# A change to a kernel

A Trainium2 kernel in Tile for eight cores. Each change is traced through the code before it is run; then its result is given, and at the end why.

## The inputs

From the reference program:

~~~python
D_MODEL = 1024
BATCH = 1
SEQ = 512
DEPTH = 1
ATTN_HEADS = 8
HEAD_DIM = 64
ATTN_WIDTH = ATTN_HEADS * HEAD_DIM
CONV_WIDTH = D_MODEL - ATTN_WIDTH
CONV_KERNEL = 31
D_FF = 2816
FFN_KERNEL = 3
BLOCK_Q = 128
IN_WIDTH = 3 * ATTN_WIDTH + 2 * CONV_WIDTH
EPS = 1e-6
MIX_WIDTH = D_MODEL
HG_HEADS = 4
HG_DK = 128
HG_DV = 128
HG_KEY_WIDTH = HG_HEADS * HG_DK
HG_VAL_WIDTH = HG_HEADS * HG_DV
HG_CHUNK = 64
ATT_HEADS = 8
ATT_KV_HEADS = 2
ATT_GROUP = ATT_HEADS // ATT_KV_HEADS
ATT_HD = 64
ATT_Q_WIDTH = ATT_HEADS * ATT_HD
ATT_KV_WIDTH = ATT_KV_HEADS * ATT_HD
WINDOW = 128
ATT_BLOCK = 128
HG_COLS = 2 * HG_KEY_WIDTH + 2 * HG_VAL_WIDTH
ATT_COLS = ATT_Q_WIDTH + 2 * ATT_KV_WIDTH
IN_COLS = HG_COLS + ATT_COLS
CONV_W = 3
_drawn_inputs = setup_float32
def setup_float32(seed=0):
    out = dict(first_inputs(seed))
    for name, value in second_inputs(seed + 1).items():
        if name != "x":
            out[name + "_2"] = value
    return out
def setup_float32(seed=0):
    import zlib
    import numpy as np
    out = dict(_drawn_inputs(seed))
    spreads = {}
    factors = {'norm1_g': 3.983,
     'q_norm_g': 8.0,
     'k_norm_g': 8.0,
     'conv_dw_b': 4.268,
     'conv_ln_g': 5.813,
     'conv_ln_b': 8.0,
     'norm2_g': 4.181,
     'ffn_dw_b': 8.0,
     'norm_mix_w_2': 3.323,
     'b_attn_2': 47.008,
     'hg_norm_w_2': 18.988,
     'sinks_2': 64.0,
     'norm_ffn_w_2': 12.406,
     'conv_b_2': 17.893,
     'final_norm_w_2': 22.957}
    for name, (base, spread) in spreads.items():
        noise = np.random.default_rng([zlib.crc32(name.encode()), seed]).standard_normal(out[name].shape)
        drawn = base * np.exp(spread * noise) if base else spread * noise
        out[name] = __import__('jax').numpy.asarray(drawn.astype(out[name].dtype))
    for name, factor in factors.items():
        out[name] = (out[name] * factor).astype(out[name].dtype)
    return out
def setup_inputs():
    return {k: jnp.asarray(v).astype(jnp.bfloat16) for k, v in setup_float32(0).items()}
~~~

## The kernel

This version passes the check below. Parts that the changes do not touch are left out, as marked.

~~~python
from contextlib import ExitStack
import concourse.bass as bass
from concourse import mybir
BF = mybir.dt.bfloat16
F32 = mybir.dt.float32
HF = mybir.dt.float16
ALU = mybir.AluOpType
ACTF = mybir.ActivationFunctionType
AX = mybir.AxisListType
ENG = mybir.EngineType
GROUPS = [list(range(8))]
EPS = 1e-6
NEG = -1.0e9
ALL8 = ("core_a", "core_b", "hbm")
TW = (128, 128, 96)
LO = slice(0, 64)
HI = slice(64, 128)
# ... lines 18 to 38 left out
def _body(tc, ins, outs):
# ... lines 40 to 42 left out
    vec = nc.vector
    pool = nc.gpsimd
    mm = nc.tensor.matmul
# ... lines 46 to 50 left out
    def all_gather(*pairs):
        exchange(*pairs, repeat="R p f -> S p R f")
    def all_to_all(dst, src):
        exchange((dst, src), rearrange="R p S f -> S p R f")
    def after(dma, ins):
        tc.add_manual_dep(dma.ins, ins.ins.name,
                          mybir.DependencyInfo(mybir.DependencyClass.Sync, mybir.DependencyReason.DATA), reason="weights behind the exchange")
# ... lines 58 to 64 left out
    ):
        def bank(name):
            return pm.tile([128, 512], F32, name=name, tag="mm")
        def small(name):
            return pq.tile([128, 512], F32, name=name, tag="sm")
        def tbank(name, dt):
            return ptp.tile([128, 1024], dt, name=name, tag="tp")
        ph1 = ExitStack()
        w1 = ph1.enter_context(tc.sbuf_pool(name="w1", bufs=1))
        x_sb = w1.tile([128, 4, 1024], BF, name="x_sb")
        xv = ins["x"][0].rearrange("(t p) d -> p t d", p=128)
        for t in range(4):
            nc.sync.dma_start(out=x_sb[:, t, :], in_=xv[:, t, :])
        pid = nc.sync.partition_id()
        rg = pid // 2
        cg = pid % 2
        kv = pid // 4
        nc.scalar.preload_act_table_set("natural_log_exp_and_others")
        vta = cst.tile([128, 128], BF, name="vta")
        vec.memset(vta[:], 0.0)
        vtb = cst.tile([128, 128], BF, name="vtb")
        vec.memset(vtb[:], 0.0)
# ... lines 87 to 90 left out
        qd(out=vta[0:8, :], in_=rows(ins["norm1_g"][0]))
        qd(out=vta[8:9, 0:64], in_=ins["q_norm_g"][:, :])
        qd(out=vta[8:9, 64:128], in_=ins["k_norm_g"][:, :])
        qd(out=vta[10:26, 0:64], in_=ins["conv_dw_w"][0, 0:31:2, :])
        qd(out=vta[10:25, 64:128], in_=ins["conv_dw_w"][0, 1:31:2, :])
        win = wts.tile([128, 8, 320], BF, name="win")
        for i, off in enumerate((1536, 2048, 0, 512, 1024)):
            nc.sync.dma_start(
                out=win[:, :, i * 64:(i + 1) * 64],
# ... lines 100 to 112 stand in the diff
            sp(out=rowc(r), in_=twice(ins[nm][:, :]))
        xo = wk.tile([128, 512], BF, name="xo")
        sp(out=xo[:], in_=ins["x"][0][bass.ds(rg * 128, 128), half])
# ... lines 116 to 128 stand in the diff
            sp(out=vtb[base + 9:base + 11, :], in_=ins[bn][0, 0:256].rearrange("(j p) -> j p", p=128))
            sp(out=vtb[base + 11:base + 12, 0:96], in_=ins[bn][:, 256:352])
        sp(out=vtb[72:74, :], in_=ins["lb_logits_2"][:, :])
        sp(out=vtb[74:75, 64:128], in_=ins["hg_norm_w_2"][:, :])
        sp(out=vtb[75:76, 0:64], in_=ins["b_attn_2"][:, bass.ds(pid * 64, 64)])
        sp(out=vtb[75:76, 64:128], in_=ins["b_attn_2"][:, bass.ds(kv * 64 + 512, 64)])
        bv = cst.tile([1, 64], BF, name="bv")
# ... lines 136 to 141 stand in the diff
                           fill=1.0, base=0, channel_multiplier=1)
        mhalf = cst.tile([128, 4], F32, name="mhalf")
        pool.memset(mhalf[:], -0.5)
        wz = cst.tile([128, 512], BF, name="wz")
        vec.memset(wz[:], 0.0)
        onesf = cst.tile([128, 128], F32, name="onesf")
        vec.memset(onesf[:], 1.0)
        ones = cst.tile([128, 128], BF, name="ones")
        vec.memset(ones[:], 1.0)
        bd = cst.tile([128, 128], BF, name="bd")
        vec.memset(bd[:], 0.0)
        vec.memset(bd[LO, 0:64], 1.0)
        vec.memset(bd[HI, 64:128], 1.0)
        hind = cst.tile([128, 2], F32, name="hind")
        vec.memset(hind[:], 0.0)
        vec.memset(hind[LO, 0:1], 1.0)
        vec.memset(hind[HI, 1:2], 1.0)
        eps_t = cst.tile([128, 1], F32, name="eps_t")
        vec.memset(eps_t[:], EPS)
        ident = cst.tile([128, 128], BF, name="ident")
        vec.tensor_copy(ident[:], identf[:])
        identh = cst.tile([128, 128], HF, name="identh")
        vec.tensor_copy(identh[:], identf[:])
        idst = cst.tile([128, 64], F32, name="idst")
        vec.tensor_copy(idst[LO, :], identf[LO, 0:64])
        vec.tensor_copy(idst[HI, :], identf[HI, 64:128])
        zer = cst.tile([128, 512], F32, name="zer")
        vec.memset(zer[:], 0.0)
        cpad = w1.tile([128, 544], HF, name="cpad")
        vec.memset(cpad[:], 0.0)
        msk1 = cst.tile([128, 128], BF, name="msk1")
# ... lines 173 to 175 left out
        msk2 = cst.tile([128, 256], BF, name="msk2")
        pool.memset(msk2[:], 0.0)
        pool.affine_select(out=msk2[:, 0:128], in_=msk2[:, 0:128], pattern=[[1, 128]], compare_op=ALU.is_gt,
                           fill=NEG, base=0, channel_multiplier=-1)
        pool.affine_select(out=msk2[:, 128:256], in_=msk2[:, 128:256], pattern=[[-1, 128]], compare_op=ALU.is_ge,
                           fill=NEG, base=0, channel_multiplier=1)
        tri = cst.tile([128, 128], F32, name="tri")
        pool.memset(tri[:], 1.0)
        pool.affine_select(out=tri[:], in_=tri[:], pattern=[[1, 128]], compare_op=ALU.is_ge,
# ... lines 185 to 197 stand in the diff
        act(junk2[:], x_sb[:, 0, :], ACTF.Square, accum_out=ssq[:, 0:1])
        act(junk2[:], x_sb[:, 1, :], ACTF.Square, accum_out=ssq[:, 1:2])
        act(junk2[:], x_sb[:, 3, :], ACTF.Square, accum_out=ssq[:, 3:4])
        vec.scalar_tensor_tensor(junk[:], x_sb[:, 2, :], 1.0, x_sb[:, 2, :], ALU.mult, ALU.mult, accum_out=ssq[:, 2:3])
        vec.tensor_copy(va[:], tpa[:, 0:128])
        def rsqrt(o, i, scale):
            act(o, i, ACTF.Ln, scale=scale, bias=eps_t[:])
            act(o, o, ACTF.Exp, scale=-0.5)
        def spread(cols, name, src=None):
            n = cols.shape[1]
            dg = wk.tile([128, n, 128], F32, name=name + "_dg", tag="dg", bufs=2)
            vec.tensor_tensor(dg[:], identf[:].unsqueeze(1).broadcast_to([128, n, 128]),
                              cols.unsqueeze(2).broadcast_to([128, n, 128]), ALU.mult)
            return dg[:].rearrange("p t r -> p (t r)")
        xg = w1.tile([128, 8, 512], HF, name="xg")
        ab_ps = bank("ab_ps")
        rstd1 = w1.tile([128, 4], F32, name="rstd1")
# ... lines 215 to 236 stand in the diff
                           va[:, 10:26].unsqueeze(2).broadcast_to([128, 16, 64]), ALU.mult)
        def row_rstd(ss, name):
            r = wk.tile([128, 4], F32, name=name)
            pool.tensor_scalar(r[:], ss, 1.0 / 1024, EPS, ALU.mult, ALU.add)
            pool.tensor_tensor(r[:], r[:], mhalf[:], ALU.pow)
            return r
        qk_ps = bank("qk_ps")
        for k in range(8):
            mm(qk_ps[:], lhsT=win[:, k, 128:256], rhs=xg[:, k, :], start=(k == 0), stop=(k == 7))
        ab = w1.tile([128, 512], F32, name="ab")
        vec.tensor_tensor(ab[:], ab_ps[:], rb1[:], ALU.mult)
        def sigmoid_exp(o, i):
            act(o, i, ACTF.Exp, scale=-1.0)
            act(o, o, ACTF.Ln, bias=1.0)
            act(o, o, ACTF.Exp, scale=-1.0)
        sgb = w1.tile([64, 512], F32, name="sgb")
        sigmoid_exp(sgb[:], ab[HI, :])
        qk = w1.tile([128, 512], F32, name="qk")
        vec.tensor_tensor(qk[:], qk_ps[:], rb1[:], ALU.mult)
        vec.tensor_tensor(cpad[LO, 30:542], ab[LO, :], sgb[:], ALU.mult)
        vec.tensor_copy(cpad[HI, 29:541], cpad[LO, 30:542])
        v_ps = bank("v_ps")
        for t in range(4):
            for k in range(8):
                mm(v_ps[:, t * 64:(t + 1) * 64], lhsT=xg[:, k, t * 128:(t + 1) * 128],
                   rhs=win[:, k, 256:320], start=(k == 0), stop=(k == 7))
        qks = w1.tile([128, 512], BF, name="qks")
        act(qks[:], qk[:], ACTF.Square)
        qss = small("qss")
        mm(qss[:], lhsT=bd[:], rhs=qks[:], start=True, stop=True)
# ... lines 267 to 278 left out
        vc = cst.tile([128, 3], F32, name="vc")
# ... lines 280 to 287 left out
        cvo = w1.tile([128, 256], F32, name="cvo")
        act(cvo[:], cv_ps[:, 0:256], ACTF.Identity, bias=vc[:, 0:1])
        csq = w1.tile([128, 256], F32, name="csq")
        pool.tensor_tensor(csq[:], cvo[:], cvo[:], ALU.mult)
        zs = {}
        def z_block(i):
            w = 128 * (i + 1)
            z = bank("z")
            mm(z[:, 0:w], lhsT=qT[:, i * 128:(i + 1) * 128], rhs=kT[:, 0:w], start=True, stop=False)
            mm(z[:, w - 128:w], lhsT=ident[:], rhs=msk1[:], start=False, stop=True)
            zs[i] = z
        aws = {}
        def sb_scan(i):
            w = 128 * (i + 1)
            sg = w1.tile([128, 512], F32, name="sg", tag="sg", bufs=2)
            act(sg[:, 0:w], zs[i][:, 0:w], ACTF.Sigmoid, scale=-0.125)
            pr = w1.tile([128, 513], F32, name="pr", tag="pr", bufs=3)
            pool.memset(pr[:, w:w + 1], 1.0)
            vec.tensor_tensor_scan(pr[:, 0:w][:, ::-1], sg[:, 0:w][:, ::-1], zer[:, 0:w], 1.0, ALU.mult, ALU.add)
            prs[i] = pr
        def sb_diff(i, eng):
            w = 128 * (i + 1)
            aws[i] = aw = w1.tile([128, 512], HF, name="aw", tag="aw", bufs=3)
            eng.tensor_tensor(aw[:, 0:w], prs[i][:, 1:w + 1], prs[i][:, 0:w], ALU.subtract)
        prs = {}
        at_ps = bank("at_ps")
        def av_block(i):
            w = 128 * (i + 1)
            tp = tbank("tpw", HF)
            for j in range(i + 1):
# ... lines 318 to 323 stand in the diff
        z_block(3)
        st_ps = small("st_ps")
        for c in range(2):
            mm(st_ps[:, c:4:2], lhsT=cvo[:, c * 128:(c + 1) * 128], rhs=hind[:], start=True, stop=True)
            mm(st_ps[:, 4 + c:8:2], lhsT=csq[:, c * 128:(c + 1) * 128], rhs=hind[:], start=True, stop=True)
        st = w1.tile([128, 8], F32, name="st")
        vec.tensor_copy(st[:], st_ps[:, 0:8])
        st_all = w1.tile([128, 8, 8], F32, name="st_all")
        all_gather((st_all[:], st[:]))
        sb_scan(3)
        sb_diff(3, pool)
        z_block(2)
        sb_scan(2)
# ... lines 337 to 351 stand in the diff
        vec.tensor_tensor(msq[:], ms[:, 4:8], msq[:], ALU.subtract)
        vec.tensor_scalar(msq[:], msq[:], 0.0, EPS, ALU.max, ALU.add)
        lrs = w1.tile([128, 4], F32, name="lrs")
# ... lines 355 to 362 stand in the diff
            for h in range(2):
# ... lines 364 to 384 stand in the diff
        act(p1[LO, :, 0, :], a4, ACTF.Copy)
        for h in range(2):
# ... lines 387 to 394 stand in the diff
        all_to_all(mx[:], pay1[:])
        def scaled(xt, gcol, name):
            t = wk.tile([128, 4, 128], F32, name=name, tag="xresg", bufs=2)
# ... lines 398 to 403 stand in the diff
        def residual(bk, res, resg, gcol, name, dt, final=False):
            xn = wk.tile([128, 4, 128], F32, name=name, tag="xres", bufs=3)
            sq = wk.tile([128, 4, 128], BF, name=name + "_sq", tag="n_sq")
            ss = small(name + "_ss")
            pays, evs = [], []
            for h in range(2):
                pays.append(wk.tile([128, 128 + h], F32, name=name + "_p%d" % h, tag="n_p%d" % h))
                evs.append(wk.tile([128, 8, 128 + h], F32, name=name + "_e%d" % h, tag="n_e%d" % h, bufs=2))
            p16 = [t[:].bitcast(dt) for t in pays]
            def pay(h):
                for k in range(2):
                    vec.scalar_tensor_tensor(p16[h][:, k * 128:(k + 1) * 128], bk[h][:, k * 128:(k + 1) * 128],
                                             vb[:, gcol + 2 * h + k:gcol + 2 * h + k + 1], resg[:, 2 * h + k, :], ALU.mult, ALU.add)
            def plain(h):
                vec.tensor_tensor(xn[:, 2 * h:2 * h + 2, :], bk[h][:, 0:256].rearrange("p (k t) -> p k t", k=2), res[:, 2 * h:2 * h + 2, :], ALU.add)
# ... lines 419 to 424 stand in the diff
            pay(1)
            vec.tensor_copy(pays[1][:, 128:129], ss[:, 0:1])
            all_gather((evs[0][:], pays[0][:]), (evs[1][:], pays[1][:]))
            return xn, [t[:].bitcast(dt) for t in evs], evs[1][:, :, 128]
        def row_sums(sv, name):
            s4 = wk.tile([128, 4], F32, name=name + "_s4")
            vec.tensor_tensor(s4[:], sv[:, 0:8:2], sv[:, 1:8:2], ALU.add)
            return row_rstd(s4[:], name + "_rs")
        def hblk(evs, n):
            h, c, k = n // 4, (n // 2) % 2, n % 2
            return c * 4 + h * 2 + k, evs[h][:, c:8:2, k * 128:(k + 1) * 128]
        marks_op = {}
        def out_proj(w, m, name):
            bk = []
            for h in range(2):
                ps = bank(name + "_ps")
                for d in range(2):
                    for r in range(8):
                        c = (2 * h + d) * 128
                        i = mm(ps[:, d * 128:(d + 1) * 128], lhsT=w[:, r, c:c + 128], rhs=m[:, r, :], start=(r == 0), stop=(r == 7))
# ... lines 445 to 460 stand in the diff
            def gate_a(j, ps):
                w = TW[j]
                gs[j] = g = wk.tile([128, 514], F32, name=name + "_g", tag="ffn_g", bufs=3)
                pool.memset(g[:, 0:2], 0.0)
                vec.tensor_tensor(g[0:w, 2:514], ps, rb[0:w, :], ALU.mult)
                as_[j] = a0 = wk.tile([128, 512], F32, name=name + "_a0", tag="ffn_a", bufs=3)
                act(a0[0:w], g[0:w, 2:514], ACTF.Identity, scale=tapc(j, 2), bias=vb[0:w, vbase + 9 + j:vbase + 10 + j])
            def gate_b(j):
                w = TW[j]
                g, a0 = gs[j], as_[j]
                vec.scalar_tensor_tensor(a0[0:w], g[0:w, 1:513], tapc(j, 1), a0[0:w], ALU.mult, ALU.add)
                vec.scalar_tensor_tensor(a0[0:w], g[0:w, 0:512], tapc(j, 0), a0[0:w], ALU.mult, ALU.add)
                s = wk.tile([128, 512], F32, name=name + "_s", tag="ffn_s", bufs=2)
                act(s[0:w], a0[0:w], ACTF.Silu)
                s2 = wk.tile([128, 512], F32, name=name + "_s2", tag="ffn_s2", bufs=3)
                pool.tensor_tensor(s2[0:w], s[0:w], rb[0:w, :], ALU.mult)
                s2s[j] = s2
            def val(j, ps):
                w = TW[j]
                pay = wk.tile([128, 8, 128], dt, name=name + "_pay%d" % j, tag="f_pay%d" % j)
                pv = pay[0:w].rearrange("p (r s) t -> p r s t", s=2)
                r4 = lambda a: a.rearrange("p (r t) -> p r t", r=4)
                vec.tensor_tensor(pv[:, :, 0, :], r4(ps), r4(s2s[j][0:w]), ALU.mult)
                vec.tensor_copy(pv[:, :, 1, :], pv[:, :, 0, :])
                rc = wk.tile([128, 8, 128], dt, name=name + "_rc%d" % j, tag="f_rc%d" % j)
# ... lines 486 to 500 stand in the diff
            gate_a(2, g2)
            gate_b(1)
            gate_b(2)
            val(0, u0)
            u1 = up(480, 128, "_u1")
            val(1, u1)
            u2 = up(608, 96, "_u2")
            val(2, u2)
            bk = [bank(name + "_d%d" % h) for h in range(2)]
            def down(j, h, first, last):
                w = TW[j]
                for r in range(8):
                    for d in range(2):
                        c = (2 * h + d) * 128
                        mm(bk[h][:, d * 128:(d + 1) * 128], lhsT=wd[0:w, r, j, c:c + 128], rhs=rcs[j][0:w, r, :],
                           start=(first and r == 0 and d == 0), stop=(last and r == 7 and d == 1), skip_group_check=True)
            for j in range(3):
                for h in range(2):
                    down(j, h, j == 0, j == 2)
            return bk, marks
        bk1 = out_proj(wout, mx, "x1")
# ... lines 522 to 528 stand in the diff
                           (448, rg * 128 - cg * 64 + 1088, 64), (512, pid * 64 + 1024, 64),
                           (576, kv * 64 + 2688, 64), (0, rg * 128, 128), (384, pid * 64 + 1536, 64)):
            after(sp(out=win2[:, :, lo:lo + n], in_=w2[:, bass.ds(off, n)].rearrange("(k p) c -> p k c", p=128)), mk1["up"])
        x2, e2, sums2 = residual(bkf, x1, x1g, 4, "x2", HF)
        _dump("x2", x2[:])
        ph2 = ExitStack()
        w2p = ph2.enter_context(tc.sbuf_pool(name="w2p", bufs=1, reuse_waits="tile"))
        def f32t(name, shape=(128, 512)):
            return w2p.tile(list(shape), F32, name=name)
        nc.scalar.preload_act_table_set("natural_log_exp_and_others")
        lbd = f32t("lbd", (128, 1))
        pool.tensor_tensor(lbd[:], vb[:, 72:73], vb[:, 73:74], ALU.subtract)
# ... lines 541 to 543 left out
        pool.tensor_scalar(oml[:], lb[:], -1.0, 1.0, ALU.mult, ALU.add)
        nml = f32t("nml", (128, 1))
        pool.tensor_scalar(nml[:], oml[:], -1.0, None, ALU.mult)
        sink = f32t("sink", (128, 1))
        pool.tensor_copy(sink[:], sink_b[:])
        qb8 = f32t("qb8", (128, 1))
        pool.tensor_scalar(qb8[:], vb[:, 75:76], 0.125, None, ALU.mult)
        vbl = w2p.tile([128, 4, 2, 128], HF, name="vbl")
        pool.memset(vbl[:], 0.0)
        ge = f32t("ge", (128, 8))
        pool.memset(ge[:], 0.0)
        bvp = small("bvp")
# ... lines 556 to 561 stand in the diff
                b, h = hblk(e2, s)
                marks[lo] = mm(ps.rearrange("p (r t) -> p r t", r=4), lhsT=win2[:, b, lo:lo + n], rhs=h, start=(s == 0), stop=(s == 7))
        hf_ps = bank("hf_ps")
        qk2_ps = bank("qk2_ps")
        proj2(128, 128, hf_ps[:], range(4))
        proj2(256, 128, qk2_ps[:], range(4))
        proj2(128, 128, hf_ps[:], range(4, 8))
        s42 = f32t("s42", (128, 4))
        vec.tensor_tensor(s42[:], sums2[:, 0:8:2], sums2[:, 1:8:2], ALU.add)
        rs2 = f32t("rs2", (128, 4))
        rsqrt(rs2[:], s42[:], 1.0 / 1024)
        rbd2 = spread(rs2[:], "m")
        rb2ps = small("rb2ps")
        mm(rb2ps[:], lhsT=onesf[:], rhs=rbd2, start=True, stop=True)
        proj2(256, 128, qk2_ps[:], range(4, 8))
        rb2 = f32t("rb2")
        act(rb2[:], rb2ps[:], ACTF.Copy)
        hfs = f32t("hfs")
        vec.tensor_tensor(hfs[:], hf_ps[:], rb2[:], ALU.mult)
# ... lines 581 to 583 left out
        vec.tensor_tensor(qks2[:], qk2_ps[:], rb2[:], ALU.mult)
        lnf = f32t("lnf")
        act(lnf[:], sf[:], ACTF.Ln, scale=oml[:], bias=lb[:])
        kk = f32t("kk")
        pool.tensor_scalar(kk[:], sf[:], nml[:], oml[:], ALU.mult, ALU.add)
        q2 = w2p.tile([64, 512], HF, name="q2")
        vec.tensor_scalar(q2[:], qks2[LO, :], 0.125, qb8[LO, :], ALU.mult, ALU.add)
        k2 = w2p.tile([64, 512], HF, name="k2")
        vec.tensor_scalar(k2[:], qks2[HI, :], vb[HI, 75:76], None, ALU.add)
        vn = w2p.tile([128, 4, 192], HF, name="vn")
# ... lines 594 to 599 stand in the diff
                   rhs=win2[:, c * 4 + h * 2 + k, 448:640], start=(s == 0), stop=(s == 7))
        for t in range(4):
            act(vn[:, t, :], vcol(t), ACTF.Copy, scale=rs2[:, t:t + 1])
        pool.tensor_tensor(vn[:, :, 128:192], vn[:, :, 128:192], bvb[:].unsqueeze(1).broadcast_to([128, 4, 64]), ALU.add)
# ... lines 604 to 621 stand in the diff
        bcf = bc[:].rearrange("p i l -> p (i l)")
        en = f32t("en")
        act(en[:], bcf, ACTF.Exp, scale=-1.0)
        ep = f32t("ep")
        act(ep[:], bcf, ACTF.Exp)
        gd = f32t("gd", (128, 7))
        pool.tensor_tensor(gd[:], cb[:, 1:8, 31], cb[:, 0:7, 31], ALU.subtract)
        act(ge[:, 0:7], gd[:], ACTF.Exp)
        ger = f32t("ger", (128, 64, 8))
# ... lines 631 to 643 stand in the diff
        for t in range(4):
# ... lines 645 to 654 stand in the diff
        for h in range(2):
            hv = hu[h][:].rearrange("p (v i) -> p i v", i=8)
            for t in range(4):
                mm(hv[:, 2 * t:2 * t + 2, :], lhsT=kn[:, t, :], rhs=vbl[:, t, :, h * 64:(h + 1) * 64], start=True, stop=True)
# ... lines 659 to 679 stand in the diff
            for i in (2 * t, 2 * t + 1):
                if i:
                    mm(o_ps[:, i * 64:(i + 1) * 64], lhsT=T[:, :, i - 1], rhs=qt[:, i * 64:(i + 1) * 64], start=False, stop=(i == 2 * t + 1))
        osq = w2p.tile([128, 512], BF, name="osq")
        act(osq[:], o_ps[:], ACTF.Square)
        pb = w2p.tile([128, 4, 256], HF, name="pb")
# ... lines 686 to 697 stand in the diff
        pT = w2p.tile([128, 1024], HF, name="pT")
        vec.tensor_copy(pT[:, 128:512], tp2[:, 128:512])
        vec.tensor_copy(pT[:, 512:1024], tp2[:, 512:1024])
        a2_ps = bank("a2_ps")
        for i in range(4):
            lo = 0 if i else 128
            for c in range(lo, 256, 128):
                mm(a2_ps[LO, i * 128:(i + 1) * 128], lhsT=vn[:, i - 1 + c // 128, 128:192], rhs=pT[:, i * 256 + c:i * 256 + c + 128],
# ... lines 706 to 719 stand in the diff
        wo2 = ins["w_out_2"][0]
        first = marks[256]
        after(sp(out=wout2[HI, :, :], in_=wo2[0:512, half].rearrange("(r p) c -> p r c", p=64)), first)
        after(sp(out=wout2[LO, :, :], in_=wo2[512:1024, half].rearrange("(r p) c -> p r c", p=64)), first)
        wup2 = wts.tile([128, 8, 704], BF, name="wup2", tag="wup")
        for i, nm_ in enumerate(("w_gate_2", "w_up_2")):
            after(sp(out=wup2[:, :, i * 352:(i + 1) * 352], in_=ins[nm_][0].rearrange("(k p) c -> p k c", p=128)), first)
        wdown2 = wts.tile([128, 8, 3, 512], BF, name="wdown2", tag="wdown")
        for j in range(3):
            load_down(wdown2, ins["w_down_2"][0], j, first)
        m2 = wk.tile([128, 8, 128], BF, name="m2")
        all_to_all(m2[:], pay2[:])
        x2g = scaled(x2, 8, "x2g")
        nc.scalar.preload_act_table_set("silu_and_others")
        warm(6)
        bk3 = out_proj(wout2, m2, "x3")
        x3, e3, sums3 = residual(bk3, x2, x2g, 8, "x3", BF)
        _dump("x3", x3[:])
        x3g = scaled(x3, 12, "x3g")
        bk4, _ = ffn(e3, sums3, wup2, wdown2, 60, "f2", BF)
        x4 = wk.tile([128, 4, 128], F32, name="x4", tag="xres", bufs=3)
# ... lines 741 to 769 stand in the diff
                else:
                    act(yo[:, 2 * r:2 * r + 2, :], y16[:, 2 * r:2 * r + 2, 0:256], ACTF.Copy, scale=rsf[:, r:r + 1])
            for c in range(2):
                sp(out=ov[h, :, :, c, :], in_=yo[:, c:8:2, :])
~~~

## The check

Each version is built for the chip and then run in the instruction-level simulator with its race detector on. The run must end, and the outputs must be finite and agree with the reference within bounds. A version can fail by a data race, a semaphore race, a deadlock, NaN or inf, wrong values, a read of memory that it has not written, or a refusal by the build. The simulator fills memory that was never written with NaN and refuses most reads of bytes that still belong to an earlier tile. Tile gives a tile its slot at its first write; tiles of one tag take their slots in the order in which the code first writes them, while other ready work may be reordered; a deadlock over slots is found when the kernel is built.

## Change 1, to the kernel above

~~~diff
--- before.py
+++ after.py
@@ -100,13 +100,6 @@
                 in_=ins["w_in"][0, :, bass.ds(pid * 64 + off, 64)].rearrange("(k p) c -> p k c", p=128))
         sp = nc.sync.dma_start
         half = bass.ds(cg * 512, 512)
-        wout = wts.tile([128, 8, 512], BF, name="wout", tag="wout")
-        sp(out=wout[LO, :, :], in_=ins["w_out"][0][0:512, half].rearrange("(r p) c -> p r c", p=64))
-        sp(out=wout[HI, :, :], in_=ins["w_out"][0][512:1024, half].rearrange("(r p) c -> p r c", p=64))
-        wup = wts.tile([128, 8, 704], BF, name="wup", tag="wup")
-        for i in range(2):
-            sp(out=wup[:, :, i * 352:(i + 1) * 352],
-               in_=ins["w_up"][0, :, bass.ds(pid * 352 + i * 2816, 352)].rearrange("(k p) c -> p k c", p=128))
         vtc = cst.tile([3, 128], BF, name="vtc")
         rowc = lambda r: vtc[r:r + 1, :].rearrange("o (h c) -> o h c", h=2)
         for r, nm in enumerate(("conv_dw_b", "conv_ln_g", "conv_ln_b")):
@@ -116,13 +109,6 @@
         for i, nm in enumerate(("norm2_g", "norm_mix_w_2", "norm_ffn_w_2")):
             sp(out=vtb[4 * i:4 * i + 4, :], in_=rows(ins[nm][0][half]))
         sp(out=vtb[12:16, :], in_=rows(ins["final_norm_w_2"][half]))
-        def load_down(t, src, j, gate):
-            w = TW[j]
-            d = sp(out=t[0:w, :, j, :], in_=src[:, half].rearrange("(r q) c -> q r c", q=352)[j * 128:j * 128 + w, :, :])
-            if gate is not None:
-                after(d, gate)
-        wdown = wts.tile([128, 8, 3, 512], BF, name="wdown", tag="wdown")
-        load_down(wdown, ins["w_down"][0], 0, None)
         for base, wn, bn in ((48, "ffn_dw_w", "ffn_dw_b"), (60, "conv_w_2", "conv_b_2")):
             for j, w in enumerate(TW):
                 sp(out=vtb[base + 3 * j:base + 3 * j + 3, 0:w], in_=ins[wn][0, :, j * 128:j * 128 + w])
@@ -136,6 +122,19 @@
         sp(out=bv[:], in_=ins["b_attn_2"][:, bass.ds(kv * 64 + 640, 64)])
         sink_b = cst.tile([128, 1], BF, name="sink_b")
         sp(out=sink_b[:], in_=ins["sinks_2"][0:1, 0:1].broadcast_to([128, 1]))
+        wout = wts.tile([128, 8, 512], BF, name="wout", tag="wout")
+        sp(out=wout[LO, :, :], in_=ins["w_out"][0][0:512, half].rearrange("(r p) c -> p r c", p=64))
+        sp(out=wout[HI, :, :], in_=ins["w_out"][0][512:1024, half].rearrange("(r p) c -> p r c", p=64))
+        wup = wts.tile([128, 8, 704], BF, name="wup", tag="wup")
+        for i in range(2):
+            sp(out=wup[:, :, i * 352:(i + 1) * 352],
+               in_=ins["w_up"][0, :, bass.ds(pid * 352 + i * 2816, 352)].rearrange("(k p) c -> p k c", p=128))
+        def load_down(t, src, j, gate):
+            w = TW[j]
+            d = sp(out=t[0:w, :, j, :], in_=src[:, half].rearrange("(r q) c -> q r c", q=352)[j * 128:j * 128 + w, :, :])
+            if gate is not None:
+                after(d, gate)
+        wdown = wts.tile([128, 8, 3, 512], BF, name="wdown", tag="wdown")
         identf = cst.tile([128, 128], F32, name="identf")
         pool.memset(identf[:], 0.0)
         pool.affine_select(out=identf[:], in_=identf[:], pattern=[[-1, 128]], compare_op=ALU.not_equal,
@@ -185,13 +184,21 @@
                            fill=0.0, base=0, channel_multiplier=-1)
         pool.memset(tri[LO, 64:128], 0.0)
         def warm(n):
-            ps = tbank("warm", BF)[:].bitcast(F32)
+            ps = small("warm")
             for _ in range(n):
-                mm(ps[:, 0:512], lhsT=wz[:, 0:128], rhs=wz[:], start=True, stop=True)
+                mm(ps[:], lhsT=wz[:, 0:128], rhs=wz[:], start=True, stop=True)
         warm(15)
         va = cst.tile([128, 128], F32, name="va")
-        tpa = tbank("tpa", BF)
+        tpa = small("tpa")[:].bitcast(BF)
+        tpx = {}
+        def x_transpose(k):
+            tpx[k] = tp = (tbank("tpx", BF)[:] if k % 3 == 0 else bank("tpx")[:].bitcast(BF))
+            for t in range(4):
+                nc.tensor.transpose(tp[:, t * 128:(t + 1) * 128], x_sb[:, t, k * 128:(k + 1) * 128], ident[:])
+        x_transpose(0)
+        x_transpose(1)
         nc.tensor.transpose(tpa[:, 0:128], vta[:], ident[:])
+        x_transpose(2)
         ssq = w1.tile([128, 4], F32, name="ssq")
         junk = w1.tile([128, 1024], BF, name="junk", tag="sg", bufs=2)
         junk2 = w1.tile([128, 1024], BF, name="junk2", tag="sg", bufs=2)
@@ -215,22 +222,20 @@
         rbp = small("rbp")
         rb1 = w1.tile([128, 512], F32, name="rb1")
         for k in range(8):
-            tp = tbank("tpx", BF)
-            for t in range(4):
-                nc.tensor.transpose(tp[:, t * 128:(t + 1) * 128], x_sb[:, t, k * 128:(k + 1) * 128], ident[:])
+            tp = tpx[k]
             if k == 1:
                 rsqrt(rstd1[:], ssq[:], 1.0 / 1024)
             if k % 3 == 1:
                 act(xg[:, k, :], tp[:, 0:512], ACTF.Copy, scale=va[:, k:k + 1])
             else:
                 vec.tensor_scalar(xg[:, k, :], tp[:, 0:512], va[:, k:k + 1], None, ALU.mult)
-            if k:
-                mm(ab_ps[:], lhsT=win[:, k - 1, 0:128], rhs=xg[:, k - 1, :], start=(k == 1), stop=False)
-            if k == 3:
+            if k + 3 < 8:
+                x_transpose(k + 3)
+            mm(ab_ps[:], lhsT=win[:, k, 0:128], rhs=xg[:, k, :], start=(k == 0), stop=(k == 7))
+            if k == 1:
                 rbd = spread(rstd1[:], "rb1")
             if k == 5:
                 mm(rbp[:], lhsT=onesf[:], rhs=rbd, start=True, stop=True)
-        mm(ab_ps[:], lhsT=win[:, 7, 0:128], rhs=xg[:, 7, :], start=False, stop=True)
         act(rb1[:], rbp[:], ACTF.Copy)
         cdg = w1.tile([128, 16, 64], BF, name="cdg")
         pool.tensor_tensor(cdg[:], idst[:].unsqueeze(1).broadcast_to([128, 16, 64]),
@@ -318,6 +323,7 @@
                 nc.tensor.transpose(tp[:, j * 128:(j + 1) * 128], aws[i][:, j * 128:(j + 1) * 128], identh[:])
             awT = w1.tile([128, 512], HF, name="awT", tag="awT", bufs=2)
             act(awT[:, 0:w], tp[:, 0:w], ACTF.Copy)
+            warm(1)
             for j in range(i + 1):
                 mm(at_ps[LO, i * 128:(i + 1) * 128], lhsT=v1[:, j, :], rhs=awT[:, j * 128:(j + 1) * 128],
                    start=(j == 0), stop=(j == i))
@@ -337,15 +343,11 @@
         sb_diff(2, pool)
         z_block(1)
         sb_scan(1)
-        vb = cst.tile([128, 128], F32, name="vb")
-        tpb = tbank("tpb", BF)
-        nc.tensor.transpose(tpb[:, 0:128], vtb[:], ident[:])
-        act(vb[:], tpb[:, 0:128], ACTF.Copy)
         z_block(0)
         ms = w1.tile([128, 8], F32, name="ms")
         got_stats = vec.tensor_reduce(ms[:], st_all[:].rearrange("p r c -> p c r"), axis=AX.X, op=ALU.add)
+        load_down(wdown, ins["w_down"][0], 0, got_stats)
         load_down(wdown, ins["w_down"][0], 1, got_stats)
-        load_down(wdown, ins["w_down"][0], 2, got_stats)
         msq = w1.tile([128, 4], F32, name="msq")
         vec.tensor_scalar(ms[:], ms[:], 1.0 / 512, None, ALU.mult)
         vec.tensor_tensor(msq[:], ms[:, 0:4], ms[:, 0:4], ALU.mult)
@@ -355,8 +357,6 @@
         pool.tensor_tensor(lrs[:], msq[:], mhalf[:], ALU.pow)
         lgm = spread(ms[:, 0:4], "lgm")
         sb_diff(1, vec)
-        sb_scan(0)
-        sb_diff(0, vec)
         av_block(3)
         ln_ps = bank("ln_ps")
         def ln_spread(s, lg):
@@ -364,21 +364,18 @@
                 mm(ln_ps[h * 64:h * 64 + 64, s * 256:(s + 1) * 256], lhsT=onesf[:, 0:64], rhs=lg[:, h * 256:(h + 1) * 256], start=True, stop=True)
         ln_spread(0, lgm)
         lgr = spread(lrs[:], "lgr")
+        sb_scan(0)
+        sb_diff(0, vec)
         av_block(2)
         ln_spread(1, lgr)
         av_block(1)
-        xoT = wk.tile([128, 4, 128], F32, name="xoT", tag="xres", bufs=3)
-        tpo = tbank("tpo", BF)
-        for k in range(4):
-            nc.tensor.transpose(tpo[:, k * 128:(k + 1) * 128], xo[:, k * 128:(k + 1) * 128], ident[:])
-        act(xoT[:].rearrange("p k t -> p (k t)"), tpo[:, 0:512], ACTF.Copy)
         av_block(0)
         lx = w1.tile([128, 256], F32, name="lx")
         vec.tensor_tensor(lx[:], cvo[:], ln_ps[:, 0:256], ALU.subtract)
         vec.tensor_tensor(lx[:], lx[:], ln_ps[:, 256:512], ALU.mult)
+        sgc = w1.tile([128, 256], F32, name="sgc")
+        act(sgc[:], lx[:], ACTF.Sigmoid, scale=vc[:, 1:2], bias=vc[:, 2:3])
         vec.tensor_scalar(lx[:], lx[:], vc[:, 1:2], vc[:, 2:3], ALU.mult, ALU.add)
-        sgc = w1.tile([128, 256], F32, name="sgc")
-        act(sgc[:], lx[:], ACTF.Sigmoid)
         pay1 = wk.tile([128, 8, 128], HF, name="pay1")
         p1 = pay1[:].rearrange("p (r s) t -> p r s t", s=2)
         a4 = at_ps[LO, :].rearrange("p (r t) -> p r t", r=4)
@@ -387,8 +384,7 @@
             p = slice(h * 64, h * 64 + 64)
             vec.tensor_tensor(p1[HI, 2 * h:2 * h + 2, 0, :], lx[p].rearrange("p (r t) -> p r t", r=2),
                               sgc[p].rearrange("p (r t) -> p r t", r=2), ALU.mult)
-        vec.tensor_copy(p1[LO, :, 1, :], p1[LO, :, 0, :])
-        vec.tensor_copy(p1[HI, :, 1, :], p1[HI, :, 0, :])
+        vec.tensor_copy(p1[:, :, 1, :], p1[:, :, 0, :])
         _dump("pay1", pay1[:])
         ph1.close()
         mx = wk.tile([128, 8, 128], HF, name="mx1")
@@ -398,6 +394,15 @@
             for k in range(4):
                 act(t[:, k, :], xt[:, k, :], ACTF.Copy, scale=vb[:, gcol + k:gcol + k + 1])
             return t
+        vb = cst.tile([128, 128], F32, name="vb")
+        tpb = tbank("tpb", BF)
+        nc.tensor.transpose(tpb[:, 0:128], vtb[:], ident[:])
+        act(vb[:], tpb[:, 0:128], ACTF.Copy)
+        xoT = wk.tile([128, 4, 128], F32, name="xoT", tag="xres", bufs=3)
+        tpo = tbank("tpo", BF)
+        for k in range(4):
+            nc.tensor.transpose(tpo[:, k * 128:(k + 1) * 128], xo[:, k * 128:(k + 1) * 128], ident[:])
+        act(xoT[:].rearrange("p k t -> p (k t)"), tpo[:, 0:512], ACTF.Copy)
         xog = scaled(xoT, 0, "xog")
         nc.scalar.preload_act_table_set("silu_and_others")
         warm(6)
@@ -419,6 +424,7 @@
                 act(sq[:, 2 * h:2 * h + 2, :], xn[:, 2 * h:2 * h + 2, :], ACTF.Square)
                 for k in range(2):
                     mm(ss[:, 0:1], lhsT=sq[:, 2 * h + k, :], rhs=ones[:, 0:1], start=(h + k == 0), stop=(h + k == 2))
+            warm(2)
             pay(0)
             plain(0)
             plain(1)
@@ -445,16 +451,16 @@
                         marks_op.setdefault(name, i)
                 bk.append(ps)
             return bk
-        def ffn(evs, sums, wu, wd, vbase, name, dt):
+        def ffn(evs, sums, wu, wd, vbase, name, dt, started=None):
             marks = {}
-            def up(lo, w, nm, mid=None):
-                ps = bank(name + nm)
-                for n in range(8):
-                    if n == 4 and mid is not None:
-                        mid()
+            def up_part(ps, lo, w, steps):
+                for n in steps:
                     b, h = hblk(evs, n)
                     i = mm(ps[0:w].rearrange("p (r t) -> p r t", r=4), lhsT=wu[:, b, lo:lo + w], rhs=h, start=(n == 0), stop=(n == 7))
                     marks.setdefault("up", i)
+            def up(lo, w, nm):
+                ps = bank(name + nm)
+                up_part(ps, lo, w, range(8))
                 return ps[0:w]
             gs, as_, s2s, rcs = {}, {}, {}, {}
             tapc = lambda j, t: vb[0:TW[j], vbase + 3 * j + t:vbase + 3 * j + t + 1]
@@ -486,15 +492,21 @@
                 all_to_all(rc[0:w], pay[0:w])
                 rcs[j] = rc
             warm(4)
-            g0 = up(0, 128, "_g0")
+            g0, g1 = bank(name + "_g0"), bank(name + "_g1")
+            up_part(g0, 0, 128, range(4))
+            if started is not None:
+                started(marks["up"])
+            up_part(g1, 128, 128, range(4))
             rs = row_sums(sums, name)
             rbd = spread(rs[:], name)
+            up_part(g0, 0, 128, range(4, 8))
+            up_part(g1, 128, 128, range(4, 8))
             rbps = small(name + "_rbp")
-            g1 = up(128, 128, "_g1", lambda: mm(rbps[:], lhsT=onesf[:], rhs=rbd, start=True, stop=True))
+            mm(rbps[:], lhsT=onesf[:], rhs=rbd, start=True, stop=True)
             rb = wk.tile([128, 512], F32, name=name + "_rb", tag="rb")
             act(rb[:], rbps[:], ACTF.Copy)
-            gate_a(0, g0)
-            gate_a(1, g1)
+            gate_a(0, g0[:])
+            gate_a(1, g1[:])
             g2 = up(256, 96, "_g2")
             u0 = up(352, 128, "_u0")
             gate_b(0)
@@ -522,7 +534,7 @@
         x1, e1, sums1 = residual(bk1, xoT, xog, 0, "x1", HF)
         _dump("x1", x1[:])
         x1g = scaled(x1, 4, "x1g")
-        bkf, mk1 = ffn(e1, sums1, wup, wdown, 48, "f1", HF)
+        bkf, mk1 = ffn(e1, sums1, wup, wdown, 48, "f1", HF, lambda i: load_down(wdown, ins["w_down"][0], 2, i))
         win2 = wts.tile([128, 8, 640], BF, name="win2")
         w2 = ins["w_in_2"][0]
         for lo, off, n in ((128, rg * 128 + 512, 128), (256, pid * 64 + 2048, 64), (320, kv * 64 + 2560, 64),
@@ -556,6 +568,7 @@
         mm(bvp[:, 0:64], lhsT=ones[0:1, :], rhs=bv[:], start=True, stop=True)
         bvb = f32t("bvb", (128, 64))
         act(bvb[:], bvp[:, 0:64], ACTF.Copy)
+        warm(2)
         marks = {}
         def proj2(lo, n, ps, steps):
             for s in steps:
@@ -594,6 +607,13 @@
         vn_ps = [bank("vn_ps0"), bank("vn_ps1")]
         vcol = lambda t: vn_ps[t // 2][:, (t % 2) * 192:(t % 2) * 192 + 192]
         for t in range(4):
+            if t == 2:
+                zb = [bank("z2a"), bank("z2b")]
+                for i in range(4):
+                    z = zb[i // 2][:, (i % 2) * 256:(i % 2) * 256 + 256]
+                    lo = 0 if i else 128
+                    mm(z[:, lo:256], lhsT=q2[:, i * 128:(i + 1) * 128], rhs=k2[:, i * 128 - 128 + lo:i * 128 + 128], start=True, stop=False)
+                    mm(z[:, lo:256], lhsT=ident[:], rhs=msk2[:, lo:256], start=False, stop=True)
             for s in range(8):
                 h, c, k = s // 4, (s // 2) % 2, s % 2
                 mm(vcol(t), lhsT=e2[h][:, 2 * t + c, k * 128:(k + 1) * 128],
@@ -604,18 +624,17 @@
         for h in range(2):
             p = slice(h * 64, h * 64 + 64)
             pool.tensor_copy(vbl[p, :, h, :], vn[p, :, 0:128])
+        mxs = f32t("mxs", (128, 4))
+        nm = f32t("nm", (128, 4))
+        sm = f32t("sm", (128, 4))
+        es = f32t("es", (128, 4))
+        rd = f32t("rd", (128, 4))
+        vec.reduce_max(mxs[:, 0:1], zb[0][:, 128:256], axis=AX.X)
+        vec.reduce_max(mxs[:, 1:2], zb[0][:, 256:512], axis=AX.X)
         cb = f32t("cb", (128, 8, 64))
         vec.tensor_tensor_scan(cb[:].rearrange("p i l -> p (i l)"), lnf[:], zer[:], 0.0, ALU.add, ALU.add)
         hq_ps = bank("hq_ps")
         proj2(0, 128, hq_ps[:], range(8))
-        zb = [bank("z2a"), bank("z2b")]
-        for i in range(4):
-            z = zb[i // 2][:, (i % 2) * 256:(i % 2) * 256 + 256]
-            lo = 0 if i else 128
-            mm(z[:, lo:256], lhsT=q2[:, i * 128:(i + 1) * 128], rhs=k2[:, i * 128 - 128 + lo:i * 128 + 128], start=True, stop=False)
-            mm(z[:, lo:256], lhsT=ident[:], rhs=msk2[:, lo:256], start=False, stop=True)
-        gp_ps = bank("gp_ps")
-        proj2(384, 64, gp_ps[HI, :], range(8))
         bc = f32t("bc", (128, 8, 64))
         vec.tensor_tensor(bc[:], cb[:], cb[:, :, 31:32].broadcast_to([128, 8, 64]), ALU.subtract)
         vec.tensor_scalar(bc[:], bc[:], 42.0, -42.0, ALU.min, ALU.max)
@@ -631,13 +650,8 @@
         pool.tensor_copy(ger[:], ge[:].unsqueeze(1).broadcast_to([128, 64, 8]))
         rbe = f32t("rbe")
         pool.tensor_tensor(rbe[:], ep[:], rb2[:], ALU.mult)
-        mxs = f32t("mxs", (128, 4))
-        nm = f32t("nm", (128, 4))
-        sm = f32t("sm", (128, 4))
-        es = f32t("es", (128, 4))
-        rd = f32t("rd", (128, 4))
-        vec.reduce_max(mxs[:, 0:1], zb[0][:, 128:256], axis=AX.X)
-        vec.reduce_max(mxs[:, 1:2], zb[0][:, 256:512], axis=AX.X)
+        vec.reduce_max(mxs[:, 2:4], zb[1][:].rearrange("p (i s) -> p i s", i=2), axis=AX.X)
+        vec.tensor_scalar(nm[:], mxs[:], sink[:], -1.0, ALU.max, ALU.mult)
         kt = w2p.tile([128, 512], BF, name="kt")
         vec.tensor_tensor(kt[:], kk[:], en[:], ALU.mult)
         tpk = tbank("tpk", BF)
@@ -645,10 +659,6 @@
             nc.tensor.transpose(tpk[:, t * 128:(t + 1) * 128], kt[:, t * 128:(t + 1) * 128], ident[:])
         kn = w2p.tile([128, 4, 128], BF, name="kn")
         act(kn[:].rearrange("p t c -> p (t c)"), tpk[:, 0:512], ACTF.Copy)
-        vec.reduce_max(mxs[:, 2:4], zb[1][:].rearrange("p (i s) -> p i s", i=2), axis=AX.X)
-        vec.tensor_scalar(nm[:], mxs[:], sink[:], -1.0, ALU.max, ALU.mult)
-        gs = f32t("gs")
-        vec.tensor_tensor(gs[HI, :], gp_ps[HI, :], rb2[HI, :], ALU.mult)
         qt = w2p.tile([128, 512], BF, name="qt")
         vec.scalar_tensor_tensor(qt[:], hq_ps[:], 128.0 ** -0.5, rbe[:], ALU.mult, ALU.mult)
         hu = [bank("hu0"), bank("hu1")]
@@ -659,21 +669,26 @@
         sc_ps = bank("sc_ps")
         for t in range(4):
             mm(sc_ps[:, t * 128:(t + 1) * 128], lhsT=kt[:, t * 128:(t + 1) * 128], rhs=qt[:, t * 128:(t + 1) * 128], start=True, stop=True)
+        gp_ps = bank("gp_ps")
+        proj2(384, 64, gp_ps[HI, :], range(8))
         T = w2p.tile([128, 128, 8], BF, name="T")
         for h in range(2):
             vec.tensor_tensor_scan(T[:, h * 64:(h + 1) * 64, :].rearrange("p v i -> p (v i)"), hu[h][:],
                                    ger[:].rearrange("p v i -> p (v i)"), 0.0, ALU.add, ALU.mult)
+        gs = f32t("gs")
+        vec.tensor_tensor(gs[HI, :], gp_ps[HI, :], rb2[HI, :], ALU.mult)
         p2 = f32t("p2", (128, 4, 256))
         for i in range(4):
             lo = 0 if i else 128
             act(p2[:, i, lo:256], zb[i // 2][:, (i % 2) * 256 + lo:(i % 2) * 256 + 256], ACTF.Exp, bias=nm[:, i:i + 1], accum_out=sm[:, i:i + 1])
         act(es[:], nm[:], ACTF.Exp, bias=sink[:])
+        vec.tensor_tensor(rd[:], sm[:], es[:], ALU.add)
+        vec.reciprocal(rd[:], rd[:])
         scm = w2p.tile([128, 4, 128], BF, name="scm")
         vec.tensor_tensor(scm[:], sc_ps[:].rearrange("p (t c) -> p t c", t=4), tri[:].unsqueeze(1).broadcast_to([128, 4, 128]), ALU.mult)
         sgl = f32t("sgl")
         sigmoid_exp(sgl[HI, :], gs[HI, :])
-        vec.tensor_tensor(rd[:], sm[:], es[:], ALU.add)
-        vec.reciprocal(rd[:], rd[:])
+        pool.tensor_tensor(sgl[HI, :], sgl[HI, :], gs[HI, :], ALU.mult)
         o_ps = bank("o_ps")
         for t in range(4):
             mm(o_ps[:, t * 128:(t + 1) * 128], lhsT=vn[:, t, 0:128], rhs=scm[:, t, :], start=True, stop=False)
@@ -686,12 +701,12 @@
         for i in range(4):
             lo = 0 if i else 128
             vec.tensor_scalar(pb[:, i, lo:256], p2[:, i, lo:256], rd[:, i:i + 1], None, ALU.mult)
+        so_ps = small("so_ps")
+        mm(so_ps[:], lhsT=ones[:], rhs=osq[:], start=True, stop=True)
         tp2 = tbank("tp2", HF)
         for i in range(4):
             for c in range(0 if i else 128, 256, 128):
                 nc.tensor.transpose(tp2[:, i * 256 + c:i * 256 + c + 128], pb[:, i, c:c + 128], identh[:])
-        so_ps = small("so_ps")
-        mm(so_ps[:], lhsT=ones[:], rhs=osq[:], start=True, stop=True)
         orr = f32t("orr")
         act(orr[HI, :], so_ps[HI, :], ACTF.Ln, scale=1.0 / 128, bias=eps_t[HI, :])
         act(orr[HI, :], orr[HI, :], ACTF.Exp, scale=-0.5)
@@ -706,14 +721,12 @@
                    start=(c == lo), stop=(c == 128))
         og = f32t("og")
         vec.scalar_tensor_tensor(og[HI, :], o_ps[HI, :], vb[HI, 74:75], sgl[HI, :], ALU.mult, ALU.mult)
-        vec.tensor_tensor(og[HI, :], og[HI, :], gs[HI, :], ALU.mult)
         pay2 = wk.tile([128, 8, 128], BF, name="pay2")
         pv2 = pay2[:].rearrange("p (r s) t -> p r s t", s=2)
         q4 = lambda a: a.rearrange("p (r t) -> p r t", r=4)
         vec.tensor_tensor(pv2[HI, :, 0, :], q4(og[HI, :]), q4(orr[HI, :]), ALU.mult)
         act(pv2[LO, :, 0, :], q4(a2_ps[LO, :]), ACTF.Copy)
-        vec.tensor_copy(pv2[HI, :, 1, :], pv2[HI, :, 0, :])
-        vec.tensor_copy(pv2[LO, :, 1, :], pv2[LO, :, 0, :])
+        vec.tensor_copy(pv2[:, :, 1, :], pv2[:, :, 0, :])
         _dump("pay2", pay2[:])
         ph2.close()
         wout2 = wts.tile([128, 8, 512], BF, name="wout2", tag="wout")
@@ -741,29 +754,44 @@
         sq4 = wk.tile([128, 4, 128], BF, name="sq4", tag="n_sq")
         y4 = wk.tile([128, 4, 128], BF, name="y4")
         ss4 = small("ss4")
-        yrs, yes = [], []
-        tpy = tbank("tpy", BF)
-        for h in range(2):
-            s = slice(2 * h, 2 * h + 2)
-            yrs.append(wk.tile([128, 129 - h], F32, name="yr%d" % h))
-            yes.append(wk.tile([128, 8, 129 - h], F32, name="ye%d" % h, tag="n_e%d" % (1 - h), bufs=2))
+        nc.scalar.preload_act_table_set("natural_log_exp_and_others")
+        yrs = [wk.tile([128, 256], BF, name="yr%d" % h) for h in range(2)]
+        yes = [wk.tile([128, 8, 256], BF, name="ye%d" % h, tag="n_e%d" % h, bufs=2) for h in range(2)]
+        ysum = wk.tile([128, 1], F32, name="ysum")
+        ysums = wk.tile([128, 8, 1], F32, name="ysums")
+        tpys = [tbank("tpy", BF) for h in range(2)]
+        def y_part(h):
             for k in (2 * h, 2 * h + 1):
                 vec.scalar_tensor_tensor(y4[:, k, :], bk4[h][:, (k % 2) * 128:(k % 2) * 128 + 128], vb[:, 12 + k:13 + k], x3g[:, k, :], ALU.mult, ALU.add)
+        def y_send(h):
+            for k in range(2):
+                nc.tensor.transpose(tpys[h][:, k * 128:(k + 1) * 128], y4[:, 2 * h + k, :], ident[:])
+            if h:
+                act(yrs[h][:], tpys[h][:, 0:256], ACTF.Copy)
+            else:
+                vec.tensor_copy(yrs[h][:], tpys[h][:, 0:256])
+        def x4_part(h):
+            s = slice(2 * h, 2 * h + 2)
             vec.tensor_tensor(x4[:, s, :], bk4[h][:, 0:256].rearrange("p (k t) -> p k t", k=2), x3[:, s, :], ALU.add)
             act(sq4[:, s, :], x4[:, s, :], ACTF.Square)
             for k in (2 * h, 2 * h + 1):
-                nc.tensor.transpose(tpy[:, k * 128:(k + 1) * 128], y4[:, k, :], ident[:])
                 mm(ss4[:, 0:1], lhsT=sq4[:, k, :], rhs=ones[:, 0:1], start=(k == 0), stop=(k == 3))
+        y_part(0)
+        x4_part(0)
+        y_send(0)
+        x4_part(1)
+        y_part(1)
+        vec.tensor_copy(ysum[:], ss4[:, 0:1])
+        y_send(1)
         _dump("x4", x4[:])
-        vec.tensor_copy(yrs[0][:].bitcast(BF)[:, 0:256], tpy[:, 0:256])
-        vec.tensor_copy(yrs[0][:, 128:129], ss4[:, 0:1])
-        act(yrs[1][:].bitcast(BF), tpy[:, 256:512], ACTF.Copy)
-        all_gather((yes[0][:], yrs[0][:]), (yes[1][:], yrs[1][:]))
-        rsf = row_sums(yes[0][:, :, 128], "fin")
+        all_gather((yes[0][:], yrs[0][:]), (ysums[:], ysum[:]), (yes[1][:], yrs[1][:]))
+        rsf = wk.tile([128, 4], F32, name="rsf")
+        vec.tensor_tensor(rsf[:], ysums[:, 0:8:2, 0], ysums[:, 1:8:2, 0], ALU.add)
+        rsqrt(rsf[:], rsf[:], 1.0 / 1024)
         ov = out[0].rearrange("(r p) (c h f) -> h p r c f", p=128, c=2, h=2)
         for h in range(2):
             yo = wk.tile([128, 8, 256], BF, name="yo%d" % h, tag="f_yo%d" % h)
-            y16 = yes[h][:].bitcast(BF)
+            y16 = yes[h][:]
             for r in range(4):
                 if r < 3:
                     vec.tensor_scalar(yo[:, 2 * r:2 * r + 2, :], y16[:, 2 * r:2 * r + 2, 0:256], rsf[:, r:r + 1], None, ALU.mult)
~~~

### Trace

1. The diff in order.
 - Loads: `wout`, `wup` and `wdown` with `load_down` move below the small loads; the ungated load of `wdown` j=0 goes.
 - `warm` and `tpa` move from tag "tp" to "sm".
 - `x_transpose(k)` uses "tp" for k=0,3,6 and "mm" otherwise, three ahead; `ab_ps` now takes k in its own trip.
 - `warm(1)` in `av_block`; `sb_scan(0)`/`sb_diff(0)` later; `vb` and `xoT` after the first `all_to_all`.
 - `load_down` j=0,1 behind `got_stats`, j=2 behind the first up matmul.
 - `sgc` takes scale and bias from `vc`; the `p1` and `pv2` copies become 128-partition copies.
 - `residual`: `warm(2)`; `ffn`: g0 and g1 interleaved by halves.
 - Phase 2: `warm(2)`, z2 matmuls inside the vn loop, `reduce_max` earlier, `gp_ps` later, `sgl*gs` on Pool, `so_ps` before `tp2`.
 - Tail: `yrs`/`yes` in BF, separate `ysum`/`ysums`, `rsqrt` for `rsf`.

2. Moved loads. Is any name used before its definition? `load_down` is defined before `identf`, and its first call follows `got_stats`. The first reader of `wout` is `out_proj`, and of `wup` is `ffn`, both far later. `half` stays above all of them. Closed.

3. wdown coverage. `down` reads j=0,1,2. j=0 and 1 are written by the two calls after `got_stats`. j=2 is written by the lambda `load_down(wdown, ins["w_down"][0], 2, i)`, called after `up_part(g0, 0, 128, range(4))`, so `marks["up"]` exists and is the n=0 matmul. That matmul needs `e1` and `wup`, neither of which needs wdown j=2. No cycle; the write is traced before `down`, so the read waits for it. The second `ffn` passes no `started`, and `wdown2` gets all three j in its own loop.

4. Early transposes. `ident` is made before `warm(15)`, and `x_sb` is loaded at the top. Is there a slot cycle? First writes of "mm": tpx1, tpx2, then at k=0 `ab_ps`, at k=1 tpx4 (after tpx1 is read), at k=2 tpx5 (after tpx2), at k=4 tpx7 (after tpx4). At most three are live at once. "tp" gets 0, then 3 in trip k=0 after tpx0's read, then 6 in trip 3 after tpx3's read: one slot is enough. The buffer counts are in left-out lines, but phase 2 already keeps `z2a`, `z2b`, `hu0` and `hu1` open together, and each tile here is read before its successor is needed. The reads of tpx0 to 2 need only `va`, from `tpa`, which is written between transposes 1 and 2.

5. Bytes of the bitcast. `bank("tpx")[:].bitcast(BF)` is 512 fp32 = 1024 bf16 columns; the transposes fill 0:512 and the readers take `tp[:, 0:512]`. `tpa` likewise, 0:128. The Trainium skill's PSUM page says a 2-byte transpose lands each element at its own address where runs are even and start on 4-byte words; runs of 128 do. `ab_ps` accumulates in its own bank with `start=(k == 0)` and `stop=(k == 7)`, eight steps in all.

6. Tag "sm". Order: warm, `tpa`, `rbp`. `tpa` frees at `vec.tensor_copy(va[:], ...)`; `rbp` is first written at k=5, with `rbd` made at k=1. In `av_block`, `st_ps` has been copied to `st` already, so `warm(1)` meets no held tile. In `residual`, could `warm(2)` sit between the writes and read of `ss`? By indentation the Square and the `ss` matmuls are the body of `plain(h)`, so `warm(2)` precedes `plain(0)`. `ss` takes a slot at its first write, after warm. In phase 2 `bvp` is read by `bvb` before `warm(2)`. No cycle even with a single slot.

7. Late `sb_scan(0)`. z0 stays live while `at_ps` and `ln_ps` get first writes: z0, at, ln, three banks, with z3, z2 and z1 freed by their Sigmoids. `aw` has 3 slots: aw3, aw2, aw1, then aw0 after `av_block(3)` has transposed aw3. `pr0` needs `pr3` freed by `sb_diff(3, pool)`, traced earlier. `av_block(0)` follows `sb_diff(0)`.

8. `vb` and `xoT`. Printed readers between the old and new places: `lx` and `sgc` use `vc`, not `vb`. The first use is `scaled(xoT, 0, "xog")`, after both. `xoT` remains first of tag "xres".

9. `sgc`: Sigmoid(lx*vc1+vc2) is read from `lx` before the in-place affine; the write-after-read is traced, and the value equals the old one. `p1[:, :, 1, :]` copies slot 0, written on LO by the `a4` Copy over all four r, and on HI by h=0,1 over 0:2 and 2:4. `pv2` has HI and LO written before its copy.

10. ffn halves. g0 n=0..3, g1 n=0..3, then both n=4..7; start at n=0, stop at n=7, in different banks, so neither clears the other's bits. `gate_a(0, g0[:])` has w=128, a full bank. `rbps` comes after `rbd`.

11. Phase 2 banks. First writes: hf, qk2, vn0, z2a, z2b, vn1, hq, hu0, hu1, sc, gp, o, a2. At vn1: vn0, za, zb, vn1 are live; hq follows the `vn` Copies. With four slots, sc and gp wait for the hu or z banks; hu0 is freed by the first T scan, which needs only `hu` and `ger`; `gs` comes after T. No reader behind a waiting matmul needs that matmul. z at t=2 sits between finished vn groups, and `q2`, `k2`, `msk2` exist by then. z block 0 writes 128:256 only, and `reduce_max` reads 128:256 of it; `nm` follows all four columns of `mxs`.

12. `sgl*gs` on Pool: both SBUF, partitions 64 to 127, F32; GpSimd touches no PSUM. `og` = o*w*sgl, the same product as before. `rd` is after `sm` and `es`.

13. Tail. `ss4` gets k=0,1 in `x4_part(0)` and 2,3 in `x4_part(1)`; `y_send(0)` transposes between them into another bank. `ysum` is copied after k=3, and `y_part(1)` precedes `y_send(1)`. `ye` is 8*256*2 = 4096 bytes against tag sizes 4096 and 4128. Could `exchange` reject mixed dtypes or a width of 1? Its body is left out; printed calls pass F32, HF and BF, and pairs of different widths 128 and 129. `rsf` = (sum/1024 + EPS)^-0.5 through Ln/Exp, equal to the former pow; `ysums[:, 0:8:2, 0]` is [128,4].

14. Weighing: nothing met fails on any schedule. The riskiest new access is the "mm"-tag transposes sharing slots with `ab_ps`, closed by `xg[:, k, :]` being read from `tpx[k]` before `x_transpose(k + 3)`. What remains is the unseen buffer counts and the three-pair exchange of mixed dtypes. A pass is the forecast.

Verdict before the run: it passes the check (chance of passing: 84 in 100).

### Result

The version passed the check.

## Why change 1 passed

A near version read memory that it had not written, or went out of bounds:

~~~text
concourse.bass_interp.WorkerFailure: Worker process crashed during simulation: 1 (exit code 1), 2 (exit code 1), 3 (exit code 1), 4 (exit code 1), 5 (exit code 1), 6 (exit code 1), 8 (exit code 1)
Worker 1 raised RuntimeError: Attempt to read data for sbuf tensor wdown_174 (id: 16) accessed memory that's uninitialized
(The other workers' errors are in this exception's `raised`, and on stderr.)
~~~

From that version to this one:

~~~diff
--- before.py
+++ after.py
@@ -452,5 +452,5 @@
                 bk.append(ps)
             return bk
-        def ffn(evs, sums, wu, wd, vbase, name, dt):
+        def ffn(evs, sums, wu, wd, vbase, name, dt, started=None):
             marks = {}
             def up_part(ps, lo, w, steps):
@@ -495,4 +495,6 @@
             g0, g1 = bank(name + "_g0"), bank(name + "_g1")
             up_part(g0, 0, 128, range(4))
+            if started is not None:
+                started(marks["up"])
             up_part(g1, 128, 128, range(4))
             rs = row_sums(sums, name)
@@ -533,6 +535,5 @@
         _dump("x1", x1[:])
         x1g = scaled(x1, 4, "x1g")
-        bkf, mk1 = ffn(e1, sums1, wup, wdown, 48, "f1", HF)
-        load_down(wdown, ins["w_down"][0], 2, mk1["up"])
+        bkf, mk1 = ffn(e1, sums1, wup, wdown, 48, "f1", HF, lambda i: load_down(wdown, ins["w_down"][0], 2, i))
         win2 = wts.tile([128, 8, 640], BF, name="win2")
         w2 = ins["w_in_2"][0]
~~~

The riskiest edit is to the `wdown` loads. The change drops the early ungated load of j=0, loads j=0 and j=1 behind `got_stats`, and leaves j=2 to a callback inside `ffn`. In `down`, `for j in range(3)` reads all three.

What keeps j=2 right is `started(marks["up"])`. It stands after `up_part(g0, 0, 128, range(4))` and before `down`, so the DMA is traced before the matmuls that read its bytes. `marks["up"]` already exists there, and that matmul needs `e1` and `wup`, not `wdown`, so no cycle forms.

The near version differs only in those lines. It called `load_down(wdown, ins["w_down"][0], 2, mk1["up"])` after `ffn` returned, when the matmuls on j=2 had already been traced. Tile therefore gave the read no dependence on that write. The message, "sbuf tensor wdown_174 (id: 16) accessed memory that's uninitialized", fits this; it names the tensor but not the instruction, so j=2 as the slice is inferred from the differing lines.

The deciding rule is that a read depends only on writes traced earlier. It follows from Tile's tracking of RAW dependences through access history, and the message supports it.

On a chip. No chip run of this version is shown, and a pass in the simulator leaves that open.

The trace in hindsight. The forecast was right. Step 3 decided it: it follows the lambda to `started(marks["up"])`, checks that the gating matmul needs no `wdown`, and notes that the write is "traced before `down`". Those are exactly the lines the near version lacks.



Step 4 left the buffer counts open as left out, and step 11 assumed "With four slots". The pass settles that the build found no slot deadlock, but not the count itself. Step 13 rested on the left-out `exchange` body; the pass settles that the three pairs, BF, F32 of width 1 and BF, were accepted and gave right values in the simulator.

To carry over. When a weight load is moved later or into a callback in Tile, check for each slice that its DMA is traced before the first matmul that reads it, and that its gate does not itself depend on that slice.
